# A change to a kernel

A Trainium2 kernel in Tile for eight cores. Each change is traced through the code before it is run; then its result is given, and at the end why.

## The inputs

From the reference program:

~~~python
D_MODEL = 1024
BATCH = 1
SEQ = 1024
DEPTH = 1
HEAD_DIM = 64
H_GROUP = D_MODEL // 128
W_GROUP = H_GROUP * HEAD_DIM
N_GROUPS = 3
D_MIX = N_GROUPS * W_GROUP
D_IN = N_GROUPS * 4 * W_GROUP + H_GROUP
CHUNK = 64
N_LEFT_CHUNKS = 8
BAND = (N_LEFT_CHUNKS + 1) * CHUNK
REL_CLIP = 128
Q_BLOCK = 128
EPS = 1e-6
kernel_name = "hymba_style_sb_chunk_fox_hybrid"
_drawn_inputs = setup_float32
def setup_float32(seed: int = 0) -> dict:
    key = jax.random.key(0)
    ks = jax.random.split(key, 10)
    f32 = jnp.float32
    x = jax.random.normal(ks[0], (BATCH, SEQ, D_MODEL), f32)
    norm_g = 1.0 + 0.02 * jax.random.normal(ks[1], (DEPTH, D_MODEL), f32)
    w_in = jax.random.normal(ks[2], (DEPTH, D_MODEL, D_IN), f32) * D_MODEL ** -0.5
    b_forget = 3.0 + 0.5 * jax.random.normal(ks[3], (DEPTH, H_GROUP), f32)
    q_norm_ch = 1.0 + 0.02 * jax.random.normal(ks[4], (DEPTH, HEAD_DIM), f32)
    k_norm_ch = 1.0 + 0.02 * jax.random.normal(ks[5], (DEPTH, HEAD_DIM), f32)
    q_norm_fox = 1.0 + 0.02 * jax.random.normal(ks[6], (DEPTH, HEAD_DIM), f32)
    k_norm_fox = 1.0 + 0.02 * jax.random.normal(ks[7], (DEPTH, HEAD_DIM), f32)
    rel_bias = 0.5 * jax.random.normal(ks[8], (DEPTH, H_GROUP, 2 * REL_CLIP + 1), f32)
    w_out = jax.random.normal(ks[9], (DEPTH, D_MIX, D_MODEL), f32) * D_MIX ** -0.5
    return {"x": x, "norm_g": norm_g, "w_in": w_in, "b_forget": b_forget,
            "q_norm_ch": q_norm_ch, "k_norm_ch": k_norm_ch,
            "q_norm_fox": q_norm_fox, "k_norm_fox": k_norm_fox,
            "rel_bias": rel_bias, "w_out": w_out}
def setup_float32(seed=0):
    import zlib
    import numpy as np
    out = dict(_drawn_inputs(seed))
    spreads = {}
    factors = {'norm_g': 6.671,
     'q_norm_ch': 8.0,
     'k_norm_ch': 8.0,
     'q_norm_fox': 8.0,
     'k_norm_fox': 8.0,
     'rel_bias': 3.834}
    for name, (base, spread) in spreads.items():
        noise = np.random.default_rng([zlib.crc32(name.encode()), seed]).standard_normal(out[name].shape)
        drawn = base * np.exp(spread * noise) if base else spread * noise
        out[name] = __import__('jax').numpy.asarray(drawn.astype(out[name].dtype))
    for name, factor in factors.items():
        out[name] = (out[name] * factor).astype(out[name].dtype)
    return out
def setup_inputs():
    return {k: jnp.asarray(v).astype(jnp.bfloat16) for k, v in setup_float32(0).items()}
~~~

## The kernel

This version passes the check below.

~~~python
import concourse.bass as bass
import concourse.tile as tile
from concourse import mybir
BF = mybir.dt.bfloat16
FH = mybir.dt.float16
F32 = mybir.dt.float32
ALU = mybir.AluOpType
ACT = mybir.ActivationFunctionType
AX = mybir.AxisListType
NEG = -1.0e30
def input_shard_spec():
    return {}
def kernel(tc, ins, outs):
    nc = tc.nc
    x, w_in, w_out = ins["x"], ins["w_in"], ins["w_out"]
    out = outs[0]
    pid = nc.partition_id()
    S, D, NB = 1024, 1024, 8
    import contextlib
    with contextlib.ExitStack() as ctx:
        ctx.enter_context(nc.allow_non_contiguous_dma(reason="small strided parameter loads"))
        const = ctx.enter_context(tc.tile_pool(name="const", bufs=1))
        work = ctx.enter_context(tc.tile_pool(name="work", bufs=2))
        ps = ctx.enter_context(tc.tile_pool(name="ps", bufs=6, space=bass.MemoryType.PSUM))
        dram = ctx.enter_context(tc.tile_pool(name="dram", bufs=1, space=bass.MemoryType.DRAM))
        ET = mybir.EngineType
        MAN = {ET.Activation, ET.DVE, ET.PE, ET.Pool}
        ctx.enter_context(tc.manual_schedule(engines=MAN))
        def pst():
            return ps.tile([128, 512], F32, name="ps")
        def ptt(dt):
            return ps.tile([128, 1024], dt, name="pt", tag="pt", bufs=2)
        xn = [const.tile([128, D], BF, name=f"xn{b}") for b in range(NB)]
        wq = const.tile([128, 8, 129], BF, name="wq")
        wn = const.tile([128, 8, 256], BF, name="wn")
        wv = const.tile([128, 8, 384], BF, name="wv")
        def load_x(b, eng):
            eng.dma_start(out=xn[b][:], in_=x[0, b * 128:(b + 1) * 128, :])
        def load_w(dst, sec, n):
            col = pid * n + sec * 512
            nc.sync.dma_start(out=dst, in_=w_in[0, :, bass.ds(col, n)].rearrange("(k p) c -> p k c", p=128))
        gcol_b = const.tile([128, 8], BF, name="gcol_b")
        rb = const.tile([1, 257], BF, name="rb")
        load_x(0, nc.scalar)
        nc.scalar.dma_start(out=gcol_b[:], in_=ins["norm_g"][0, :].rearrange("(k p) -> p k", p=128))
        load_x(1, nc.scalar)
        load_x(2, nc.scalar)
        load_w(wq[:, :, 0:64], 0, 64)
        load_w(wq[:, :, 64:128], 1, 64)
        load_w(wq[:, :, 128:129], 12, 1)
        bfg_b = const.tile([128, 1], BF, name="bfg_b")
        nc.sync.dma_start(out=bfg_b[:], in_=ins["b_forget"][0:1, bass.ds(pid, 1)].to_broadcast([128, 1]))
        for b in range(3, 8):
            load_x(b, nc.sync)
        nc.sync.dma_start(out=rb[:], in_=ins["rel_bias"][0, bass.ds(pid, 1), :])
        for j, sec in enumerate((4, 5, 8, 9)):
            load_w(wn[:, :, 64 * j:64 * j + 64], sec, 64)
        gn_b = const.tile([128, 3], BF, name="gn_b")
        colv = lambda a: ins[a][0, :].rearrange("(p o) -> p o", o=1)
        nc.sync.dma_start(out=gn_b[0:64, 0:1], in_=colv("q_norm_ch"))
        nc.sync.dma_start(out=gn_b[64:128, 0:1], in_=colv("k_norm_ch"))
        nc.sync.dma_start(out=gn_b[0:64, 1:2], in_=colv("q_norm_fox"))
        nc.sync.dma_start(out=gn_b[0:64, 2:3], in_=colv("k_norm_fox"))
        for g in range(3):
            load_w(wv[:, :, 64 * g:64 * g + 64], 4 * g + 2, 64)
        for g in range(3):
            load_w(wv[:, :, 192 + 64 * g:192 + 64 * g + 64], 4 * g + 3, 64)
        def tri(name, dt, val_on, val_off, op, base, cm, step):
            t = const.tile([128, 128], dt, name=name)
            nc.gpsimd.memset(t[:], val_on)
            nc.gpsimd.affine_select(out=t[:], in_=t[:], pattern=[[step, 128]], compare_op=op,
                                    fill=val_off, base=base, channel_multiplier=cm)
            return t
        idb = tri("idb", BF, 1.0, 0.0, ALU.is_equal, 0, 1, -1)
        mhalf = const.tile([128, 4], F32, name="mhalf")
        nc.gpsimd.memset(mhalf[:], -0.5)
        warm = const.tile([128, 512], BF, name="warm")
        nc.vector.memset(warm[:], 0.0)
        idh = const.tile([128, 128], FH, name="idh")
        nc.vector.tensor_copy(idh[:], idb[:])
        gcol = const.tile([128, 8], F32, name="gcol")
        for _ in range(7):
            p = pst()
            nc.tensor.matmul(p[:], warm[:, 0:128], warm[:], start=True, stop=True)
        hT = const.tile([128, 8, S], BF, name="hT")
        ss = const.tile([128, 8], F32, name="ss")
        rr = const.tile([128, 8], F32, name="rr")
        rh = const.tile([128, 8], F32, name="rh")
        e64 = const.tile([128, 8], F32, name="e64")
        ms = const.tile([128, 8], F32, name="ms")
        def stats(b):
            sq = work.tile([128, D], BF, name="sqx")
            c = slice(b, b + 1)
            nc.scalar.activation(sq[:], xn[b][:], ACT.Square, accum_out=ss[:, c])
            nc.gpsimd.tensor_scalar(ms[:, c], ss[:, c], 1.0 / D, 1e-6, op0=ALU.mult, op1=ALU.add)
            nc.gpsimd.tensor_tensor(rr[:, c], ms[:, c], mhalf[:, 0:1], op=ALU.pow)
        def stats2():
            nc.gpsimd.tensor_scalar(e64[:], ms[:], 64e-6, None, op0=ALU.mult)
            nc.gpsimd.tensor_scalar(rh[:], rr[:], 0.5, None, op0=ALU.mult)
        def xT(b):
            p = ptt(BF)
            for k in range(8):
                nc.tensor.transpose(p[:, k * 128:(k + 1) * 128], xn[b][:, k * 128:(k + 1) * 128], idb[:])
            nc.vector.tensor_copy(hT[:, :, b * 128:(b + 1) * 128], p[:].rearrange("p (k t) -> p k t", k=8))
        wqs = const.tile([128, 8, 129], FH, name="wqs")
        wns = const.tile([128, 8, 256], FH, name="wns")
        wvs = const.tile([128, 8, 384], FH, name="wvs")
        def scale_w(dst, src, ks=range(8)):
            for k in ks:
                nc.vector.tensor_scalar(dst[:, k, :], src[:, k, :], gcol[:, k:k + 1], None, op0=ALU.mult)
        qk = {n: const.tile([66, S], FH, name=n) for n in ("qS", "kS", "qC", "kC", "qF", "kF")}
        qS, kS, qC, kC, qF, kF = (qk[n] for n in ("qS", "kS", "qC", "kC", "qF", "kF"))
        nS = [const.tile([128, 128], FH, name=f"nS{b}") for b in range(2)]
        fb = const.tile([128, 8], F32, name="fb")
        fl = const.tile([128, 8], F32, name="fl")
        bfg = const.tile([128, 1], F32, name="bfg")
        vv = const.tile([128, 8, 3, 64], BF, name="vv")
        sg = const.tile([128, 8, 192], F32, name="sg")
        pS = {}
        def proj_sb(b):
            p = pst()
            for k in range(8):
                nc.tensor.matmul(p[:, 0:129], hT[:, k, b * 128:(b + 1) * 128], wqs[:, k, :],
                                 start=(k == 0), stop=(k == 7))
            n = work.tile([128, 128], FH, name="nS", bufs=4)
            nc.vector.tensor_scalar(n[:], p[:, 0:128], rr[:, b:b + 1], None, op0=ALU.mult)
            nc.vector.tensor_scalar(fb[:, b:b + 1], p[:, 128:129], rr[:, b:b + 1], bfg[:], op0=ALU.mult, op1=ALU.add)
            pS[b] = n
        def sb_T(b):
            pt = pst()
            pv_ = pt[:].bitcast(FH) if hasattr(pt[:], "bitcast") else pt[:]
            for j in range(2):
                nc.tensor.transpose(pv_[:, j * 128:(j + 1) * 128], pS[b + j][:], idh[:])
            cs = slice(b * 128, (b + 2) * 128)
            nc.vector.tensor_scalar(qS[0:64, cs], pv_[0:64, 0:256], 0.125, None, op0=ALU.mult)
            nc.scalar.activation(kS[0:64, cs], pv_[64:128, 0:256], ACT.Copy)
        cum = const.tile([128, 8, 2], FH, name="cum")
        def fox_cum():
            nc.scalar.activation(fl[:], fb[:], ACT.Softplus, scale=-1.0)
            pre = const.tile([128, 8], F32, name="fpre")
            nc.vector.memset(pre[:, 0:1], 0.0)
            for b in range(1, 8):
                nc.vector.tensor_tensor(pre[:, b:b + 1], pre[:, b - 1:b], fl[:, b - 1:b], op=ALU.add)
            p = pst()
            nc.tensor.matmul(p[:, 0:8], ucum[:], fl[:], start=True, stop=False)
            nc.tensor.matmul(p[:, 0:8], onesf[:], pre[:], start=False, stop=True)
            nc.vector.tensor_copy(cum[:, :, 0], p[:, 0:8])
            nc.vector.tensor_tensor(cum[:, :, 1], p[:, 0:8], cum[:, :, 0], op=ALU.subtract)
        st = {}
        nn = [const.tile([128, 260], FH, name=f"nn{j}") for j in range(3)]
        def proj_norm(b):
            p = pst()
            for k in range(8):
                nc.tensor.matmul(p[:, 0:256], hT[:, k, b * 128:(b + 1) * 128], wns[:, k, :],
                                 start=(k == 0), stop=(k == 7))
            sq = work.tile([128, 256], F32, name="sqh")
            nc.scalar.activation(sq[:], p[:, 0:256], ACT.Square)
            r = work.tile([128, 8], F32, name="rsh", bufs=4)
            nc.vector.tensor_reduce(r[:, 0:4], sq[:].rearrange("p (g c) -> p g c", g=4), axis=AX.X, op=ALU.add)
            nc.gpsimd.tensor_scalar(r[:, 4:8], r[:, 0:4], e64[:, b:b + 1], None, op0=ALU.add)
            nc.gpsimd.tensor_tensor(r[:, 4:8], r[:, 4:8], mhalf[:], op=ALU.pow)
            n = nn[b % 3]
            nc.gpsimd.tensor_copy(n[:, 258:260], cum[:, b, :])
            st["n", b] = (p, r)
        def norm_mul(b):
            p, r = st["n", b]
            n = nn[b % 3]
            bc = lambda c: r[:, c:c + 2].unsqueeze(2).to_broadcast([128, 2, 64])
            nc.vector.tensor_tensor(n[:, 0:128].rearrange("p (g c) -> p g c", g=2),
                                    p[:, 0:128].rearrange("p (g c) -> p g c", g=2), bc(4), op=ALU.mult)
            nc.vector.tensor_tensor(n[:, 128:260].rearrange("p (g c) -> p g c", g=2)[:, :, 0:64],
                                    p[:, 128:256].rearrange("p (g c) -> p g c", g=2), bc(6), op=ALU.mult)
        pN = {}
        def norm_T(b):
            n = nn[b % 3]
            j = b % 2
            if j == 0:
                pN[0] = ptt(FH)
            pt = pN[0]
            nc.tensor.transpose(pt[:, j * 128:(j + 1) * 128], n[:, 0:128], idh[:])
            nc.tensor.transpose(pt[0:66, 256 + j * 128:256 + (j + 1) * 128], n[:, 128:194], idh[:])
            nc.tensor.transpose(pt[0:66, 512 + j * 128:512 + (j + 1) * 128], n[:, 194:260], idh[:])
            if j == 1:
                cs = slice((b - 1) * 128, (b + 1) * 128)
                nc.vector.tensor_scalar(qC[0:64, cs], pt[0:64, 0:256], gn[0:64, 0:1], None, op0=ALU.mult)
                nc.scalar.activation(kC[0:64, cs], pt[64:128, 0:256], ACT.Copy, scale=gn[64:128, 0:1])
                nc.vector.tensor_scalar(qF[:, cs], pt[0:66, 256:512], gn[0:66, 1:2], None, op0=ALU.mult)
                nc.scalar.activation(kF[:, cs], pt[0:66, 512:768], ACT.Copy, scale=gn[0:66, 2:3])
        def proj_v(b):
            p = pst()
            for k in range(8):
                nc.tensor.matmul(p[:, 0:384], hT[:, k, b * 128:(b + 1) * 128], wvs[:, k, :],
                                 start=(k == 0), stop=(k == 7))
            nc.vector.tensor_scalar(vv[:, b, :, :].rearrange("p g c -> p (g c)"), p[:, 0:192], rr[:, b:b + 1], None,
                                    op0=ALU.mult)
            gr = work.tile([128, 192], F32, name="gr", bufs=3)
            nc.scalar.activation(gr[:], p[:, 192:384], ACT.Copy, scale=rh[:, b:b + 1])
            st["g", b] = gr
        def gate(b):
            gr = st["g", b]
            th = work.tile([128, 192], F32, name="th")
            nc.scalar.activation(th[:], gr[:], ACT.Tanh)
            nc.vector.scalar_tensor_tensor(sg[:, b, :], th[:], 1.0, gr[:], op0=ALU.add, op1=ALU.mult)
        def c0_of(hf, kb):
            return max(0, kb * 128 - hf * 512)
        nkb = lambda hf: 4 * hf + 4
        lp, ap_ = {}, {}
        for hf in range(2):
            lp[hf] = const.tile([128, nkb(hf), 512], BF, name=f"lp{hf}")
            ap_[hf] = const.tile([128, nkb(hf), 512], BF, name=f"ap{hf}")
        wsb = ap_
        def sb_soft(hf, kb):
            c0 = c0_of(hf, kb)
            p = pst()
            q0 = hf * 512
            nc.tensor.matmul(p[:, c0:512], kS[:, kb * 128:(kb + 1) * 128], qS[:, q0 + c0:q0 + 512],
                             start=True, stop=True)
            nc.scalar.activation(lp[hf][:, kb, c0:512], p[:, c0:512], ACT.Softplus)
            nc.scalar.activation(ap_[hf][:, kb, c0:512], p[:, c0:512], ACT.Softplus, scale=-1.0)
            if kb >= 4 * hf:
                d = lp[hf][:, kb, c0:c0 + 128]
                nc.gpsimd.affine_select(out=d, in_=d, pattern=[[1, 128]], compare_op=ALU.is_gt,
                                        fill=0.0, base=0, channel_multiplier=-1)
        sufs = {}
        def sb_w(hf, kb):
            n = nkb(hf)
            last = kb == n - 1
            suf = sufs.get(hf)
            c0 = c0_of(hf, kb)
            p = pst()
            nc.tensor.matmul(p[:, c0:512], idb[:], ap_[hf][:, kb, c0:512], start=True, stop=False)
            nc.tensor.matmul(p[:, c0:512], ustr[:], lp[hf][:, kb, c0:512], start=False, stop=last)
            if not last:
                cp = c0_of(hf, kb + 1)
                nc.tensor.matmul(p[:, cp:512], onesb[:], suf[:, cp:512], start=False, stop=True)
            nc.scalar.activation(wsb[hf][:, kb, c0:512], p[:, c0:512], ACT.Exp, scale=-1.0)
            if kb >= 4 * hf:
                d = wsb[hf][:, kb, c0:c0 + 128]
                nc.gpsimd.affine_select(out=d, in_=d, pattern=[[1, 128]], compare_op=ALU.is_gt,
                                        fill=0.0, base=0, channel_multiplier=-1)
            if kb > 0:
                ns = work.tile([128, 512], BF, name="suf", bufs=4)
                if last:
                    nc.vector.tensor_copy(ns[:, c0:512], lp[hf][:, kb, c0:512])
                else:
                    cp = c0_of(hf, kb + 1)
                    nc.vector.tensor_tensor(ns[:, cp:512], suf[:, cp:512], lp[hf][:, kb, cp:512], op=ALU.add)
                    if cp > c0:
                        nc.vector.tensor_copy(ns[:, c0:cp], lp[hf][:, kb, c0:cp])
                sufs[hf] = ns
        def chunks_of(i, fox):
            if fox:
                return [list(range(c, min(c + 4, i + 1))) for c in range(0, i + 1, 4)]
            lo = max(0, i - 4)
            if i - lo == 4:
                return [[lo], list(range(lo + 1, i + 1))]
            return [list(range(lo, i + 1))]
        def att_z(i, fox):
            kt, qt = (kF, qF) if fox else (kC, qC)
            ch = chunks_of(i, fox)
            m = work.tile([128, 4], F32, name="mx", bufs=6)
            tiles = []
            for ci, bl in enumerate(ch):
                n = len(bl) * 128
                p = pst()
                adds = []
                for j, kb in enumerate(bl):
                    d = i - kb
                    cs = slice(j * 128, (j + 1) * 128)
                    if fox:
                        if d == 0:
                            adds.append((cs, idb[:], mc_qk[:]))
                    elif d == 1:
                        adds.append((slice(j * 128, (j + 2) * 128), idh[:], bb[:]))
                    elif d == 0 and j == 0:
                        adds.append((cs, idh[:], bb[:, 128:256]))
                    elif d == 4:
                        adds.append((cs, idb[:], mh4[:]))
                nc.tensor.matmul(p[:, 0:n], qt[:, i * 128:(i + 1) * 128], kt[:, bl[0] * 128:bl[0] * 128 + n],
                                 start=True, stop=not adds)
                for ai, (cs, l, r) in enumerate(adds):
                    nc.tensor.matmul(p[:, cs], l, r, start=False, stop=ai == len(adds) - 1)
                nc.vector.tensor_reduce(m[:, ci:ci + 1], p[:, 0:n], axis=AX.X, op=ALU.max, negate=True)
                tiles.append((p, n))
            if len(ch) == 2:
                nc.vector.tensor_tensor(m[:, 0:1], m[:, 0:1], m[:, 1:2], op=ALU.min)
            st[i, fox] = (m, tiles)
        den = const.tile([128, 8, 2], F32, name="den")
        def att_e(i, fox):
            m, tiles = st[i, fox]
            pr = work.tile([128, 1024], BF, name="pr", bufs=3)
            d = den[:, i, (1 if fox else 0):(2 if fox else 1)]
            o = 0
            for ci, (p, n) in enumerate(tiles):
                acc = d if ci == 0 else m[:, 2:3]
                nc.scalar.activation(pr[:, o:o + n], p[:, 0:n], ACT.Exp, bias=m[:, 0:1], accum_out=acc)
                o += n
            st["e", i, fox] = (pr, o, m, len(tiles))
        def att_t(i, fox):
            pr, o, m, nt = st["e", i, fox]
            d = den[:, i, (1 if fox else 0):(2 if fox else 1)]
            pt = ptt(BF)
            for j in range(o // 128):
                nc.tensor.transpose(pt[:, j * 128:(j + 1) * 128], pr[:, j * 128:(j + 1) * 128], idb[:])
            pT = work.tile([128, 1024], BF, name="pT", bufs=4)
            if fox:
                nc.vector.tensor_copy(pT[:, 0:o], pt[:, 0:o])
            else:
                nc.scalar.activation(pT[:, 0:o], pt[:, 0:o], ACT.Copy)
            if nt == 2:
                nc.vector.tensor_tensor(d, d, m[:, 2:3], op=ALU.add)
            nc.vector.reciprocal(d, d)
            gg = sg[:, i, (128 if fox else 64):(192 if fox else 128)]
            nc.gpsimd.tensor_scalar(gg, gg, d, None, op0=ALU.mult)
            st[i, fox] = pT
        PIECES = [[0, 1, 2, 3], [4, 5], [6, 7]]
        piece_of = {i: (pi, pc.index(i)) for pi, pc in enumerate(PIECES) for i in pc}
        mixed = [const.tile([128, len(pc), 192], BF, name=f"mixed{pi}") for pi, pc in enumerate(PIECES)]
        def pv(i):
            hf = i // 4
            cs = slice((i - 4 * hf) * 128, (i + 1 - 4 * hf) * 128)
            p = pst()
            for kb in range(i + 1):
                nc.tensor.matmul(p[:, 0:64], wsb[hf][:, kb, cs], vv[:, kb, 0, :], start=(kb == 0), stop=(kb == i))
            for fox in (False, True):
                pT = st[i, fox]
                lo = 0 if fox else max(0, i - 4)
                oc = slice(128, 192) if fox else slice(64, 128)
                for kb in range(lo, i + 1):
                    nc.tensor.matmul(p[:, oc], pT[:, (kb - lo) * 128:(kb - lo + 1) * 128],
                                     vv[:, kb, 2 if fox else 1, :], start=(kb == lo), stop=(kb == i))
            pi, j = piece_of[i]
            nc.vector.tensor_tensor(mixed[pi][:, j, :], p[:, 0:192], sg[:, i, :], op=ALU.mult)
        wo = const.tile([128, 12, D], BF, name="wo")
        ng = [8 // len(pc) for pc in PIECES]
        xr = [const.tile([128, 1024 // g], BF, name=f"xr{pi}") for pi, g in enumerate(ng)]
        recv = [const.tile([16 * len(pc), 8, 192], BF, name=f"recv{pi}") for pi, pc in enumerate(PIECES)]
        oall = [const.tile([128, 8, 1024 // g], BF, name=f"oall{pi}") for pi, g in enumerate(ng)]
        RG = [list(range(8))]
        def late_loads():
            for c in range(3):
                nc.sync.dma_start(out=wo[:, 4 * c:4 * c + 4, :],
                                  in_=w_out[0, 512 * c:512 * (c + 1), :].rearrange("(k p) n -> p k n", p=128))
            for pi, pc in enumerate(PIECES):
                w = 1024 // ng[pi]
                for g in range(ng[pi]):
                    for j, blk in enumerate(pc):
                        o = (g * len(pc) + j) * 16
                        nc.sync.dma_start(out=xr[pi][o:o + 16, :],
                                          in_=x[0, bass.ds(pid * 16 + blk * 128, 16), g * w:(g + 1) * w])
        def exchange(pi):
            with tc.collective(replica_groups=RG, shared_outs=[recv[pi][:]], sems=1, stream=f"a{pi}") as cc:
                (s0,) = cc.sems
                inc = cc.remote_dma_broadcast_einops(recv[pi][:], mixed[pi][:], remote_sem=s0,
                                                     rearrange="R (S p) b f -> S (b p) R f", sizes={"S": 8})
                cc.wait_inc(s0, inc, acquire=[recv[pi][:]])
        def out_proj(pi):
            M = 16 * len(PIECES[pi])
            G, W = ng[pi], 1024 // ng[pi]
            mT = const.tile([128, 12, M], BF, name=f"mT{pi}")
            for c in range(3):
                p = ptt(BF)
                stg = work.tile([64, 512], BF, name="stg")
                nc.vector.tensor_copy(stg[0:M, :].rearrange("p (r f) -> p r f", r=8),
                                      recv[pi][:, :, 64 * c:64 * c + 64])
                for j in range(4):
                    nc.tensor.transpose(p[:, j * M:(j + 1) * M], stg[0:M, j * 128:(j + 1) * 128], idb[0:M, 0:M])
                nc.vector.tensor_copy(mT[:, 4 * c:4 * c + 4, :], p[:, 0:4 * M].rearrange("p (j t) -> p j t", j=4))
            ob = const.tile([128, W], BF, name=f"ob{pi}")
            pp = pst()
            for t in range(12):
                for n in range(G):
                    nc.tensor.matmul(pp[M * n:M * n + M, 0:W], mT[:, t, :], wo[:, t, n * W:(n + 1) * W],
                                     start=(t == 0), stop=(t == 11), tile_position=(0, M * n))
            nc.vector.tensor_tensor(ob[:], pp[:, 0:W], xr[pi][:], op=ALU.add)
            return ob
        def gather(pi, ob):
            with tc.collective(replica_groups=RG, shared_outs=[oall[pi][:]], sems=1, stream=f"g{pi}") as cc:
                (s1,) = cc.sems
                inc = cc.remote_dma_broadcast_einops(oall[pi][:], ob[:], remote_sem=s1, repeat="R p f -> S p R f")
                cc.wait_inc(s1, inc, acquire=[oall[pi][:]])
            pc = PIECES[pi]
            W = 1024 // ng[pi]
            for g in range(ng[pi]):
                for j, blk in enumerate(pc):
                    o = (g * len(pc) + j) * 16
                    eng = nc.sync if pi < 2 or (g + j) % 2 == 0 else nc.scalar
                    eng.dma_start(
                        out=out[0, blk * 128:(blk + 1) * 128, g * W:(g + 1) * W].rearrange("(r p) f -> p r f", r=8),
                        in_=oall[pi][o:o + 16, :, :])
        def ctri(t, val_on, val_off, op, base, cm, step):
            nc.gpsimd.memset(t[:], val_on)
            nc.gpsimd.affine_select(out=t[:], in_=t[:], pattern=[[step, 128]], compare_op=op,
                                    fill=val_off, base=base, channel_multiplier=cm)
        ustr = const.tile([128, 128], BF, name="ustr")
        ucum = const.tile([128, 128], F32, name="ucum")
        onesf = const.tile([128, 128], F32, name="onesf")
        onesb = const.tile([128, 128], BF, name="onesb")
        flip = const.tile([128, 128], FH, name="flip")
        mc_qk = const.tile([128, 128], BF, name="mc_qk")
        mh4 = const.tile([128, 128], BF, name="mh4")
        gn = const.tile([128, 3], F32, name="gn")
        rbc = const.tile([1, 1], F32, name="rbc")
        ext = const.tile([1, 512], FH, name="ext")
        extd = dram.tile([1, 512], FH, name="extd")
        tt = const.tile([128, 256], FH, name="tt")
        bb = const.tile([128, 256], FH, name="bb")
        nc.vector.memset(ext[:], 0.0)
        for n in ("qS", "kS"):
            nc.gpsimd.memset(qk[n][64:66, :], 0.0)
        build = [
            lambda: ctri(ustr, 1.0, 0.0, ALU.is_gt, 0, 1, -1),
            lambda: ctri(ucum, 1.0 / 64, 0.0, ALU.is_ge, 0, -1, 1),
            lambda: (nc.gpsimd.memset(onesf[:], 1.0 / 64), nc.gpsimd.memset(onesb[:], 1.0)),
            lambda: [nc.gpsimd.memset(t[:, 192:194], 64.0) for t in nn],
            lambda: nc.gpsimd.memset(gn[64:66, 1:3], 1.0),
            lambda: ctri(flip, 1.0, 0.0, ALU.is_equal, -127, 1, 1),
            lambda: ctri(mc_qk, 0.0, NEG, ALU.is_ge, 0, 1, -1),
            lambda: (nc.gpsimd.memset(mh4[:], 0.0), nc.gpsimd.memset(mh4[64:128, 0:64], NEG)),
        ]
        def load_bias():
            nc.vector.tensor_copy(rbc[:], rb[:, 256:257])
            nc.vector.tensor_scalar(ext[:, 0:257], rb[:], rbc[:], None, op0=ALU.subtract)
            nc.sync.dma_start(out=extd[:], in_=ext[:])
            e0 = extd[0:1, 1:2]
            nc.sync.dma_start(out=tt[:], in_=bass.AP(tensor=e0.tensor, offset=e0.offset, ap=[[1, 128], [1, 256]]))
        def build_bb():
            p = pst()
            nc.tensor.matmul(p[:, 0:128], tt[:, 128:256], flip[:], start=True, stop=True)
            nc.tensor.matmul(p[:, 128:256], tt[:, 0:128], flip[:], start=True, stop=True)
            nc.vector.tensor_copy(bb[:], p[:, 0:256])
            nc.vector.memset(bb[0:64, 192:256], -60000.0)
        def gains():
            nc.vector.tensor_copy(gn[0:64, 0:2], gn_b[0:64, 0:2])
            nc.vector.tensor_scalar(gn[64:128, 0:1], gn_b[64:128, 0:1], 8.0, None, op0=ALU.mult)
            nc.vector.tensor_scalar(gn[0:64, 2:3], gn_b[0:64, 2:3], 8.0, None, op0=ALU.mult)
        soft0 = [(0, kb) for kb in range(3, -1, -1)]
        soft1 = [(1, kb) for kb in range(7, -1, -1)]
        for b in range(8):
            xT(b)
            stats(b)
            if b < len(build):
                build[b]()
            if b == 1:
                nc.vector.tensor_copy(gcol[:], gcol_b[:])
                scale_w(wqs, wq)
                nc.vector.tensor_copy(bfg[:], bfg_b[:])
            if b >= 2:
                proj_sb(b - 2)
            if b in (4, 6):
                sb_T(b - 4)
            if b >= 6:
                sb_soft(*soft0.pop(0))
        stats2()
        for n in ("qC", "kC"):
            nc.gpsimd.memset(qk[n][64:66, :], 0.0)
        proj_sb(6)
        load_bias()
        late_loads()
        sb_T(4)
        sb_soft(*soft0.pop(0))
        proj_sb(7)
        scale_w(wns, wn)
        sb_soft(*soft0.pop(0))
        sb_T(6)
        gains()
        fox_cum()
        for u in range(8):
            proj_norm(u)
            sb_soft(*soft1.pop(0))
            scale_w(wvs, wv, [u])
            if u >= 1:
                norm_mul(u - 1)
            if u >= 2:
                norm_T(u - 2)
        norm_mul(7)
        build_bb()
        proj_v(0)
        norm_T(6)
        proj_v(1)
        norm_T(7)
        units = [(i, fox) for i in range(8) for fox in (False, True)]
        V = lambda b: (lambda: proj_v(b))
        W = lambda hf, kb: (lambda: sb_w(hf, kb))
        G = lambda b: (lambda: gate(b))
        P = lambda i: (lambda: pv(i))
        X = lambda pi: (lambda: exchange(pi))
        def O(pi):
            return lambda: gather(pi, out_proj(pi))
        fill = {
            0: [G(0), G(1), W(0, 3), W(0, 2)],
            1: [W(0, 1), W(0, 0)],
            2: [V(2), G(2)],
            3: [P(0), V(3), G(3)],
            4: [W(1, 7), W(1, 6)],
            5: [P(1), V(4), W(1, 5)],
            6: [G(4), W(1, 4)],
            7: [P(2), W(1, 3)],
            8: [V(5), W(1, 2)],
            9: [P(3), X(0), G(5), W(1, 1), W(1, 0)],
            10: [V(6)],
            11: [P(4), G(6)],
            12: [V(7)],
            13: [P(5), X(1), G(7), O(0)],
            14: [],
            15: [P(6), O(1)],
        }
        att_z(*units[0])
        for u, un in enumerate(units):
            att_e(*un)
            if u + 1 < len(units):
                att_z(*units[u + 1])
            for f in fill[u]:
                f()
            att_t(*un)
        pv(7)
        exchange(2)
        O(2)()
~~~

## The check

Each version is built for the chip and then run in the instruction-level simulator with its race detector on. The run must end, and the outputs must be finite and agree with the reference within bounds. A version can fail by a data race, a semaphore race, a deadlock, NaN or inf, wrong values, a read of memory that it has not written, or a refusal by the build. The simulator fills memory that was never written with NaN and refuses most reads of bytes that still belong to an earlier tile. Tile gives a tile its slot at its first write; tiles of one tag take their slots in the order in which the code first writes them, while other ready work may be reordered; a deadlock over slots is found when the kernel is built.

## Change 1, to the kernel above

~~~diff
--- before.py
+++ after.py
@@ -1,6 +1,7 @@
 import concourse.bass as bass
 import concourse.tile as tile
 from concourse import mybir
+from concourse import replica_groups as rgs
 BF = mybir.dt.bfloat16
 FH = mybir.dt.float16
 F32 = mybir.dt.float32
@@ -92,6 +93,8 @@
             sq = work.tile([128, D], BF, name="sqx")
             c = slice(b, b + 1)
             nc.scalar.activation(sq[:], xn[b][:], ACT.Square, accum_out=ss[:, c])
+        def stats1(b):
+            c = slice(b, b + 1)
             nc.gpsimd.tensor_scalar(ms[:, c], ss[:, c], 1.0 / D, 1e-6, op0=ALU.mult, op1=ALU.add)
             nc.gpsimd.tensor_tensor(rr[:, c], ms[:, c], mhalf[:, 0:1], op=ALU.pow)
         def stats2():
@@ -134,20 +137,20 @@
             cs = slice(b * 128, (b + 2) * 128)
             nc.vector.tensor_scalar(qS[0:64, cs], pv_[0:64, 0:256], 0.125, None, op0=ALU.mult)
             nc.scalar.activation(kS[0:64, cs], pv_[64:128, 0:256], ACT.Copy)
-        cum = const.tile([128, 8, 2], FH, name="cum")
+        pre = const.tile([128, 8], F32, name="fpre")
+        zero8 = const.tile([128, 8], F32, name="zero8")
+        def fox_scan():
+            nc.scalar.activation(fl[:], fb[:], ACT.Softplus, scale=-1.0)
+            nc.vector.memset(pre[:, 0:1], 0.0)
+            nc.vector.tensor_tensor_scan(pre[:, 1:8], fl[:, 0:7], zero8[:, 0:7], 0.0, op0=ALU.add, op1=ALU.add)
         def fox_cum():
-            nc.scalar.activation(fl[:], fb[:], ACT.Softplus, scale=-1.0)
-            pre = const.tile([128, 8], F32, name="fpre")
-            nc.vector.memset(pre[:, 0:1], 0.0)
-            for b in range(1, 8):
-                nc.vector.tensor_tensor(pre[:, b:b + 1], pre[:, b - 1:b], fl[:, b - 1:b], op=ALU.add)
             p = pst()
             nc.tensor.matmul(p[:, 0:8], ucum[:], fl[:], start=True, stop=False)
             nc.tensor.matmul(p[:, 0:8], onesf[:], pre[:], start=False, stop=True)
-            nc.vector.tensor_copy(cum[:, :, 0], p[:, 0:8])
-            nc.vector.tensor_tensor(cum[:, :, 1], p[:, 0:8], cum[:, :, 0], op=ALU.subtract)
+            nc.vector.tensor_copy(nn[:, :, 258], p[:, 0:8])
+            nc.vector.tensor_tensor(nn[:, :, 259], p[:, 0:8], nn[:, :, 258], op=ALU.subtract)
         st = {}
-        nn = [const.tile([128, 260], FH, name=f"nn{j}") for j in range(3)]
+        nn = const.tile([128, 8, 260], FH, name="nn")
         def proj_norm(b):
             p = pst()
             for k in range(8):
@@ -157,14 +160,12 @@
             nc.scalar.activation(sq[:], p[:, 0:256], ACT.Square)
             r = work.tile([128, 8], F32, name="rsh", bufs=4)
             nc.vector.tensor_reduce(r[:, 0:4], sq[:].rearrange("p (g c) -> p g c", g=4), axis=AX.X, op=ALU.add)
-            nc.gpsimd.tensor_scalar(r[:, 4:8], r[:, 0:4], e64[:, b:b + 1], None, op0=ALU.add)
+            nc.vector.tensor_scalar(r[:, 4:8], r[:, 0:4], e64[:, b:b + 1], None, op0=ALU.add)
             nc.gpsimd.tensor_tensor(r[:, 4:8], r[:, 4:8], mhalf[:], op=ALU.pow)
-            n = nn[b % 3]
-            nc.gpsimd.tensor_copy(n[:, 258:260], cum[:, b, :])
             st["n", b] = (p, r)
         def norm_mul(b):
             p, r = st["n", b]
-            n = nn[b % 3]
+            n = nn[:, b, :]
             bc = lambda c: r[:, c:c + 2].unsqueeze(2).to_broadcast([128, 2, 64])
             nc.vector.tensor_tensor(n[:, 0:128].rearrange("p (g c) -> p g c", g=2),
                                     p[:, 0:128].rearrange("p (g c) -> p g c", g=2), bc(4), op=ALU.mult)
@@ -172,20 +173,21 @@
                                     p[:, 128:256].rearrange("p (g c) -> p g c", g=2), bc(6), op=ALU.mult)
         pN = {}
         def norm_T(b):
-            n = nn[b % 3]
+            n = nn[:, b, :]
             j = b % 2
             if j == 0:
-                pN[0] = ptt(FH)
-            pt = pN[0]
+                pN[b // 2] = ptt(FH)
+            pt = pN[b // 2]
             nc.tensor.transpose(pt[:, j * 128:(j + 1) * 128], n[:, 0:128], idh[:])
             nc.tensor.transpose(pt[0:66, 256 + j * 128:256 + (j + 1) * 128], n[:, 128:194], idh[:])
             nc.tensor.transpose(pt[0:66, 512 + j * 128:512 + (j + 1) * 128], n[:, 194:260], idh[:])
-            if j == 1:
-                cs = slice((b - 1) * 128, (b + 1) * 128)
-                nc.vector.tensor_scalar(qC[0:64, cs], pt[0:64, 0:256], gn[0:64, 0:1], None, op0=ALU.mult)
-                nc.scalar.activation(kC[0:64, cs], pt[64:128, 0:256], ACT.Copy, scale=gn[64:128, 0:1])
-                nc.vector.tensor_scalar(qF[:, cs], pt[0:66, 256:512], gn[0:66, 1:2], None, op0=ALU.mult)
-                nc.scalar.activation(kF[:, cs], pt[0:66, 512:768], ACT.Copy, scale=gn[0:66, 2:3])
+        def norm_ev(b):
+            pt = pN[b // 2]
+            cs = slice((b - 1) * 128, (b + 1) * 128)
+            nc.vector.tensor_scalar(qC[0:64, cs], pt[0:64, 0:256], gn[0:64, 0:1], None, op0=ALU.mult)
+            nc.scalar.activation(kC[0:64, cs], pt[64:128, 0:256], ACT.Copy, scale=gn[64:128, 0:1])
+            nc.vector.tensor_scalar(qF[:, cs], pt[0:66, 256:512], gn[0:66, 1:2], None, op0=ALU.mult)
+            nc.scalar.activation(kF[:, cs], pt[0:66, 512:768], ACT.Copy, scale=gn[0:66, 2:3])
         def proj_v(b):
             p = pst()
             for k in range(8):
@@ -338,9 +340,12 @@
         oall = [const.tile([128, 8, 1024 // g], BF, name=f"oall{pi}") for pi, g in enumerate(ng)]
         RG = [list(range(8))]
         def late_loads():
-            for c in range(3):
-                nc.sync.dma_start(out=wo[:, 4 * c:4 * c + 4, :],
-                                  in_=w_out[0, 512 * c:512 * (c + 1), :].rearrange("(k p) n -> p k n", p=128))
+            for g in range(3):
+                for b2 in range(2):
+                    i0 = 3 * b2 + g
+                    t0, h = i0 // 2, i0 % 2
+                    src = w_out[0, g * 512:(g + 1) * 512, :].rearrange("(a b c) n -> b c a n", b=2, c=64)
+                    nc.sync.dma_start(out=wo[h * 64:h * 64 + 64, t0:t0 + 10:3, :], in_=src[b2])
             for pi, pc in enumerate(PIECES):
                 w = 1024 // ng[pi]
                 for g in range(ng[pi]):
@@ -358,14 +363,11 @@
             M = 16 * len(PIECES[pi])
             G, W = ng[pi], 1024 // ng[pi]
             mT = const.tile([128, 12, M], BF, name=f"mT{pi}")
-            for c in range(3):
-                p = ptt(BF)
-                stg = work.tile([64, 512], BF, name="stg")
-                nc.vector.tensor_copy(stg[0:M, :].rearrange("p (r f) -> p r f", r=8),
-                                      recv[pi][:, :, 64 * c:64 * c + 64])
-                for j in range(4):
-                    nc.tensor.transpose(p[:, j * M:(j + 1) * M], stg[0:M, j * 128:(j + 1) * 128], idb[0:M, 0:M])
-                nc.vector.tensor_copy(mT[:, 4 * c:4 * c + 4, :], p[:, 0:4 * M].rearrange("p (j t) -> p j t", j=4))
+            p = ptt(BF)
+            rv = recv[pi][:].rearrange("p r f -> p (r f)")
+            for t in range(12):
+                nc.tensor.transpose(p[:, t * M:(t + 1) * M], rv[:, t * 128:(t + 1) * 128], idb[0:M, 0:M])
+            nc.vector.tensor_copy(mT[:].rearrange("p t m -> p (t m)"), p[:, 0:12 * M])
             ob = const.tile([128, W], BF, name=f"ob{pi}")
             pp = pst()
             for t in range(12):
@@ -377,8 +379,16 @@
         def gather(pi, ob):
             with tc.collective(replica_groups=RG, shared_outs=[oall[pi][:]], sems=1, stream=f"g{pi}") as cc:
                 (s1,) = cc.sems
-                inc = cc.remote_dma_broadcast_einops(oall[pi][:], ob[:], remote_sem=s1, repeat="R p f -> S p R f")
-                cc.wait_inc(s1, inc, acquire=[oall[pi][:]])
+                for arm in tc.SwitchCoreId([ET.Pool], n=128):
+                    rank = arm.logical % 8
+                    base = arm.logical - rank
+                    phys = [rgs.logical_to_physical_core_id(base + r, arm.node_id_4) for r in range(8)]
+                    to = rgs.PhysicalAddress.from_phys(phys[0], node_id=arm.node_id_4)
+                    masks = [rgs.get_dma_mask_from_physical(p, phys[0]) for p in phys]
+                    cc.remote_dma(oall[pi][:, rank, :], ob[:], remote_sem=s1, pid=to.pnc, routing_id=to.rid,
+                                  dma_engine_mask=masks[rank])
+                    if rank == 0:
+                        cc.wait_inc(s1, sum(bin(m).count("1") for m in masks), acquire=[oall[pi][:]])
             pc = PIECES[pi]
             W = 1024 // ng[pi]
             for g in range(ng[pi]):
@@ -412,7 +422,7 @@
             lambda: ctri(ustr, 1.0, 0.0, ALU.is_gt, 0, 1, -1),
             lambda: ctri(ucum, 1.0 / 64, 0.0, ALU.is_ge, 0, -1, 1),
             lambda: (nc.gpsimd.memset(onesf[:], 1.0 / 64), nc.gpsimd.memset(onesb[:], 1.0)),
-            lambda: [nc.gpsimd.memset(t[:, 192:194], 64.0) for t in nn],
+            lambda: nc.gpsimd.memset(nn[:, :, 192:194], 64.0),
             lambda: nc.gpsimd.memset(gn[64:66, 1:3], 1.0),
             lambda: ctri(flip, 1.0, 0.0, ALU.is_equal, -127, 1, 1),
             lambda: ctri(mc_qk, 0.0, NEG, ALU.is_ge, 0, 1, -1),
@@ -437,48 +447,58 @@
         soft0 = [(0, kb) for kb in range(3, -1, -1)]
         soft1 = [(1, kb) for kb in range(7, -1, -1)]
         for b in range(8):
+            stats(b)
+        for b in range(8):
             xT(b)
-            stats(b)
-            if b < len(build):
-                build[b]()
+            stats1(b)
+            build[b]()
             if b == 1:
                 nc.vector.tensor_copy(gcol[:], gcol_b[:])
                 scale_w(wqs, wq)
                 nc.vector.tensor_copy(bfg[:], bfg_b[:])
             if b >= 2:
                 proj_sb(b - 2)
-            if b in (4, 6):
-                sb_T(b - 4)
-            if b >= 6:
-                sb_soft(*soft0.pop(0))
+            if b in (5, 7):
+                sb_T(b - 5)
         stats2()
-        for n in ("qC", "kC"):
-            nc.gpsimd.memset(qk[n][64:66, :], 0.0)
+        sb_soft(*soft0.pop(0))
         proj_sb(6)
         load_bias()
         late_loads()
-        sb_T(4)
         sb_soft(*soft0.pop(0))
         proj_sb(7)
         scale_w(wns, wn)
         sb_soft(*soft0.pop(0))
+        sb_T(4)
+        nc.vector.memset(zero8[:], 0.0)
+        gains()
+        proj_norm(0)
+        sb_soft(*soft0.pop(0))
         sb_T(6)
-        gains()
-        fox_cum()
-        for u in range(8):
-            proj_norm(u)
-            sb_soft(*soft1.pop(0))
-            scale_w(wvs, wv, [u])
-            if u >= 1:
-                norm_mul(u - 1)
-            if u >= 2:
-                norm_T(u - 2)
-        norm_mul(7)
-        build_bb()
-        proj_v(0)
-        norm_T(6)
-        proj_v(1)
-        norm_T(7)
+        fox_scan()
+        for n in ("qC", "kC"):
+            nc.gpsimd.memset(qk[n][64:66, :], 0.0)
+        for u in range(1, 11):
+            if u < 8:
+                proj_norm(u)
+            elif u == 9:
+                build_bb()
+            elif u == 10:
+                proj_v(1)
+            else:
+                proj_v(0)
+            if u == 1:
+                fox_cum()
+            if soft1:
+                sb_soft(*soft1.pop(0))
+            if u < 9:
+                scale_w(wvs, wv, [u - 1])
+            if 2 <= u <= 9:
+                norm_mul(u - 2)
+            if u >= 3:
+                norm_T(u - 3)
+                if u % 2 == 0:
+                    norm_ev(u - 3)
         units = [(i, fox) for i in range(8) for fox in (False, True)]
         V = lambda b: (lambda: proj_v(b))
         W = lambda hf, kb: (lambda: sb_w(hf, kb))
@@ -499,9 +519,9 @@
             8: [V(5), W(1, 2)],
             9: [P(3), X(0), G(5), W(1, 1), W(1, 0)],
             10: [V(6)],
-            11: [P(4), G(6)],
-            12: [V(7)],
-            13: [P(5), X(1), G(7), O(0)],
+            11: [P(4), G(6), O(0)],
+            12: [V(7), G(7)],
+            13: [P(5), X(1)],
             14: [],
             15: [P(6), O(1)],
         }
~~~

### Trace

1. Hunks in order.
- An import adds `rgs`.
- `stats` is split; `stats1` takes the two GpSimd lines that write `ms` and `rr`.
- `fox_scan` takes over `fl` and `pre` and adds `zero8`; `fox_cum` now writes `nn[:, :, 258]` and `nn[:, :, 259]`.
- `nn` becomes one tile of [128, 8, 260]; the `e64` add moves from GpSimd to VectorE; the copy from `cum` goes.
- `norm_T` loses its evacuation to `norm_ev`; `pN` is keyed by `b // 2`.
- `late_loads` fills `wo` in a new row order with six DMAs.
- `out_proj` does 12 transposes straight from `recv` into one `pt` bank; `stg` goes.
- `gather` becomes a per-core switch with `cc.remote_dma` to one core.
- The `build` memset covers all of `nn`.
- The main sequence is re-pipelined: u runs 1 to 10, with `proj_v`, `build_bb` and `scale_w` at new places.
- `fill` moves `O(0)` to 11 and `G(7)` to 12.

2. `stats`/`stats1`. All eight `stats(b)` are issued first and write `ss[:, b]` on ScalarE; `stats1(b)` reads that column later. `proj_sb(b - 2)` reads `rr[:, b-2:b-1]`: at b=2 column 0 was written at b=0, and at b=7 column 5 at b=5. `sqx` has two slots with ScalarE as only user, so they turn over in queue order. Closed by `stats1(b)` standing above `proj_sb(b - 2)`.

3. `nS` has four slots. `proj_sb(4)` at b=6 takes the slot of `pS[0]`; its reader `sb_T(0)` is at b=5. `proj_sb(5)` at b=7 takes that of `pS[1]`. After the loop `proj_sb(6)` needs the slot of `pS[2]`, read by `sb_T(2)` at b=7. `sb_T(4)` and `sb_T(6)` follow `proj_sb(5)` and `proj_sb(7)`. Is `qS` ready for the first `sb_soft(0, 3)`? It reads columns 384 to 511, written by `sb_T(2)`. `soft1` begins after `sb_T(6)`. No cycle shows here.

4. Scan. `nc.vector.memset(zero8[:], 0.0)` precedes `fox_scan()`, and `fb` column 7 is written in `proj_sb(7)` before it. `pre[:, 0:1]` is 0, and `pre[:, 1:8]` is the running sum of `fl[:, 0:7]`, the same values as the old loop. Both inputs start at partition 0, so the Trainium skill's hang condition for inputs in different quadrants does not arise.

5. `nn` bytes per block: 0:128, 128:192 and 194:258 come from `norm_mul` (the second view has 66 columns per group); 192:194 from the memset; 258 and 259 from `fox_cum` at u=1. `norm_T(0)` at u=3 is the first reader, after `norm_mul(0)` at u=2. All 260 columns are written before it. `fox_cum` has one PSUM tensor input in each instruction, within the skill's limit.

6. `pN`. At u=3 `norm_T(0)` takes a `pt` slot, u=4 adds `norm_T(1)`, then `norm_ev(1)` as 4 is even; similarly u=6, 8, 10 give `norm_ev(3)`, `(5)`, `(7)`. `gains()` is before all. PSUM holds three `proj_norm` tiles plus one soft tile at a middle trip such as u=5 (pn5, pn4, pn3, soft), against 6 slots; `rsh` has 4 slots for 3 live. Closed by the counts.

7. The re-pipelined loop's `proj_v` and `scale_w`. Question: are all eight k slices of `wvs` written before `proj_v(0)`?
The writer is `if u < 9: scale_w(wvs, wv, [u - 1])`, the only one for `wvs`.
- u=1: `proj_norm(1)`, then slice 0.
- u=4: `proj_norm(4)`, then slice 3.
- u=7: `proj_norm(7)`, then slice 6.
- u=8: `u < 8` is false, `u == 9` and `u == 10` are false, so the `else` runs `proj_v(0)`. Only afterwards in the same trip comes `scale_w(wvs, wv, [7])`.
`proj_v(0)` runs `for k in range(8)` with `wvs[:, k, :]`, so its last matmul reads `wvs[:, 7, :]`. In program order no instruction has written those 384 fp16 columns. `wvs` already has its address from slice 0, so the read does not lack a slot.
Could Tile order the later write first? Tile derives dependencies from traced accesses: a read followed by a write becomes a write-after-read edge, so the VectorE write of slice 7 waits for the matmul. The read therefore precedes the write on every schedule. `const` has one buffer and `wvs` its own name, so nothing else fills these bytes. This is not a race, since the pair is ordered, in the wrong direction.

8. Consequence. With NaN in slice 7, p[:, 0:384] becomes NaN in the accumulation; `vv[:, 0]` and `gr` for block 0 carry it into `gate(0)`, `pv` and the output. In the earlier version, u=0..7 had `scale_w(wvs, wv, [u])` and `proj_v(0)` stood after the loop, so the slices were complete.

9. `wo`. Flat 64-column blocks of `recv` are i = 3r + g. With r = 2a + b, i = 6a + 3b + g, so t = 3a + (3b+g)//2 and h = (3b+g)%2. The code's `t0, h = i0 // 2, i0 % 2` and `t0:t0 + 10:3` give a=0..3; the largest is t=11 at t0=2. The six (t0, h) pairs are distinct and cover all rows. Closed.

10. `out_proj`. For M=64, 12·64 = 768 columns of BF, 1536 bytes in one 2 KiB bank; `rv` has 1536 columns, 12 of 128. Even contiguous runs satisfy the skill's rule for 2-byte transposes. Closed.

11. `gather`. Every rank sends `ob` to `phys[0]` into `oall[pi][:, rank, :]`; only rank 0 waits for the sum of the eight masks' counts. The other ranks still issue `out` stores from an `oall` that no printed line fills for them. Whether those outputs count, and whether an acquire in one arm covers the rest, the printed lines do not show. It is a second suspicion left open, and it lies later than step 7.

12. `fill`. `V(7)` then `G(7)` at 12 keeps `gr` before `gate`; `O(0)` at 11 follows `X(0)` at 9. `att_t(7)` reads `sg` only after 15's earlier trips. Nothing fails here.

13. Weighing. The certain fault, and the first met, is the read of `wvs[:, 7, :]` by `proj_v(0)` at u=8 ahead of its only write. NaN would be its symptom, and the gather question comes much later. The forecast is a failure as a read of unwritten memory.

Verdict before the run: it reads memory that it has not written, or goes out of bounds (chance of passing: 4 in 100).

### Result

The version read memory that it had not written, or went out of bounds.

~~~text
concourse.bass_interp.WorkerFailure: Worker process crashed during simulation: 1 (exit code 1), 2 (exit code 1), 3 (exit code 1), 4 (exit code 1), 5 (exit code 1), 6 (exit code 1), 7 (exit code 1), 8 (exit code 1)
Worker 1 raised RuntimeError: Attempt to read data for sbuf tensor wvs_189 (id: 34) accessed memory that's uninitialized
(The other workers' errors are in this exception's `raised`, and on stderr.)
~~~

## Trying a fix

Step 7 found it: the uninitialized sbuf tensor `wvs_189` that Worker 1 names is `wvs`, whose slice 7 `proj_v(0)` reads at u=8 before `scale_w(wvs, wv, [7])`. A repair must put that read later; exchanging the trips of `build_bb()` and `proj_v(0)` does so.

~~~diff
--- before.py
+++ after.py
@@ -482,5 +482,5 @@
             if u < 8:
                 proj_norm(u)
-            elif u == 9:
+            elif u == 8:
                 build_bb()
             elif u == 10:
~~~

Slices 0 to 7 of `wvs` are then written by the end of u=8, before `proj_v(0)` at u=9 and `proj_v(1)` at u=10. `build_bb()` needs only `tt` and `flip`, and its PSUM tile adds one to a few live ones of six. The main remaining risk is `gather`: ranks other than 0 store from an `oall` that no printed line fills, a second fault that the first may have hidden. Chance of passing: 66 in 100.

The patched version read memory that it had not written, or went out of bounds.

~~~text
concourse.bass_interp.WorkerFailure: Worker process crashed during simulation: 2 (exit code 1), 3 (exit code 1), 4 (exit code 1), 5 (exit code 1), 6 (exit code 1), 7 (exit code 1), 8 (exit code 1)
Worker 2 raised RuntimeError: Attempt to read data for sbuf tensor oall0_221 (id: 64) accessed memory that's uninitialized
(The other workers' errors are in this exception's `raised`, and on stderr.)
~~~

### A second try, on top of the first

The first fault is gone: no worker names `wvs` any more, and a fault that it hid shows. Workers 2 to 8 crash and worker 1 does not; Worker 2 names `oall0_221`. In `gather(0, ob)` every rank's `cc.remote_dma` goes to `phys[0]`, so `oall[0]` is filled on rank 0 alone, and only there does `cc.wait_inc` acquire it. The stores below the arms run on every core and read `oall[pi][o:o + 16, :, :]`, which on the seven others nobody wrote. `gather` is the same for all three pieces. For a right `out`, each core that stores needs all eight slices and a wait for them. Storing on rank 0 alone would leave seven cores' `out` unwritten, so the one-destination send is the fault: the broadcast and its unconditional `wait_inc` return for every piece.

~~~diff
--- before.py
+++ after.py
@@ -380,14 +380,6 @@
             with tc.collective(replica_groups=RG, shared_outs=[oall[pi][:]], sems=1, stream=f"g{pi}") as cc:
                 (s1,) = cc.sems
-                for arm in tc.SwitchCoreId([ET.Pool], n=128):
-                    rank = arm.logical % 8
-                    base = arm.logical - rank
-                    phys = [rgs.logical_to_physical_core_id(base + r, arm.node_id_4) for r in range(8)]
-                    to = rgs.PhysicalAddress.from_phys(phys[0], node_id=arm.node_id_4)
-                    masks = [rgs.get_dma_mask_from_physical(p, phys[0]) for p in phys]
-                    cc.remote_dma(oall[pi][:, rank, :], ob[:], remote_sem=s1, pid=to.pnc, routing_id=to.rid,
-                                  dma_engine_mask=masks[rank])
-                    if rank == 0:
-                        cc.wait_inc(s1, sum(bin(m).count("1") for m in masks), acquire=[oall[pi][:]])
+                inc = cc.remote_dma_broadcast_einops(oall[pi][:], ob[:], remote_sem=s1, repeat="R p f -> S p R f")
+                cc.wait_inc(s1, inc, acquire=[oall[pi][:]])
             pc = PIECES[pi]
             W = 1024 // ng[pi]
~~~

Every core then receives eight slices of `oall` for each piece, and its stores wait for the whole count, in the form that the passing kernel used. The collective order, with `O(0)` at 11 before `X(1)` at 13, is the same on all cores. Worker 1 reported no fault up to this point, which speaks for the rest of the rewrite. Wrong values or a race in the new pipeline could still show, as no run has reached the comparison. Chance of passing: 88 in 100.

The patched version passed the check.

The run confirms both patches together; it was not on a chip. The broadcast cures the fault but gives up the one-destination `gather`, leaving `rgs` unused. Two claims of the tries are wrong, and a third is unsupported. "A repair must put that read later": moving `scale_w` above the projections would also serve. "only there does `cc.wait_inc` acquire it": the wait is declared on rank 0 alone, but below the join of the arms it binds the stores on every core. Unsupported is "so the one-destination send is the fault": no printed line shows whether the seven cores' `out` counts, so stores on rank 0 alone remain untested.

## Why change 1 failed

The rule that decides the first fault is Tile's: it keeps the printed order of a read and a later write of the same bytes. Before the change `scale_w(wvs, wv, [u])` ran for u=0 to 7 and `proj_v(0)` came after the loop.

The second fault goes by another rule: a push fills only the buffers of the cores that it addresses, and a wait orders a later reader of the buffer that it acquires but writes nothing. Before the change each sender pushed its slice to every receiver.

A chip would be harmed too: the matmul would multiply whatever bytes lay in slice 7, giving wrong values in the gate of block 0 and in `vv[:, 0]`, which every `pv(i)` reads (not run).

The trace in hindsight. The forecast was right. Step 7 decided it: the trip u=8 traced by hand, with its `else` arm. Five steps contain false words. Step 1 says the memset "covers all of `nn`"; it covers columns 192:194 of each of the eight blocks. Step 5 calls `norm_T(0)` the first reader of `nn`; the subtract in `fox_cum` reads column 258 at u=1, after the copy that writes it. Step 11 says "only rank 0 waits"; the wait is merely declared in that arm, and `cc.wait_inc` itself holds no engine there. Step 12 says "`att_t(7)` reads `sg` only after 15's earlier trips"; `att_t` for i=7 runs in trips 14 and 15, and `G(7)` at 12 precedes both. Step 13 says that NaN would be the symptom; the simulator refused the read itself, so the run ended before any NaN could reach an output.

Step 11 left two doubts open. The one about the wait falls away: a dependent after the join of the arms waits for the largest count announced in any arm, so an acquire in one arm does cover it. The other was a real fault: only `phys[0]` receives, and the first try's run stopped at the unfilled `oall`.

To carry over. When a loop is re-pipelined and a reader moves into the same trip as the last slice of a per-trip write, run the final trips by hand and check that the write stands above the reader. When a send is narrowed to fewer cores, check every core that still reads the destination.
